# A change to a kernel

A Trainium2 kernel in raw Bass. Each change is traced through the code before it is run; then its result is given, and at the end why.

## The inputs

From the reference program:

~~~python
D_MODEL = 1024
BATCH = 1
SEQ = 512
DEPTH = 1
CHUNK = 64
CONV_K = 4
GDN_HEADS = 8
GDN_DK = 128
GDN_DV = 128
SSD_INNER = D_MODEL
SSD_HEADDIM = 64
SSD_HEADS = SSD_INNER // SSD_HEADDIM
SSD_GROUPS = 4
SSD_HPG = SSD_HEADS // SSD_GROUPS
SSD_STATE = 128
RET_HEADS = 4
RET_DK = 128
RET_DV = 256
ROPE_BASE = 10000.0
N_BRANCH = 3
MEM_LEN = 256
XA_HEADS = 4
XA_DH = D_MODEL // XA_HEADS
N_EXPERTS = 16
N_EXPERT_GROUPS = 4
EXPERTS_PER_GROUP = N_EXPERTS // N_EXPERT_GROUPS
TOP_K = 2
D_EXPERT = 512
MOE_BLOCK = 128
DN_ALPHA = (2 * DEPTH) ** 0.25
DN_BETA = (8 * DEPTH) ** -0.25
LN_EPS = 1e-5
RMS_EPS = 1e-6
GDN_QKV = 2 * GDN_HEADS * GDN_DK + GDN_HEADS * GDN_DV
SSD_XBC = SSD_INNER + 2 * SSD_GROUPS * SSD_STATE
SPLIT_SIZES = (GDN_QKV, GDN_HEADS * GDN_DV, GDN_HEADS, GDN_HEADS,
               SSD_XBC, SSD_INNER, SSD_HEADS,
               RET_HEADS * RET_DK, RET_HEADS * RET_DK, RET_HEADS * RET_DV, RET_HEADS * RET_DV,
               N_BRANCH * D_MODEL)
~~~

The reference program's inputs, by name, type and shape:

~~~text
x: float32 [1, 512, 1024]
mem: float32 [1, 256, 1024]
mix_w_in: float32 [1, 1024, 13344]
gdn_conv_w: float32 [1, 4, 3072]
gdn_a_log: float32 [1, 8]
gdn_dt_bias: float32 [1, 8]
gdn_norm_w: float32 [1, 128]
ssd_conv_w: float32 [1, 4, 2048]
ssd_conv_b: float32 [1, 2048]
ssd_a_log: float32 [1, 16]
ssd_dt_bias: float32 [1, 16]
ssd_d: float32 [1, 16]
ssd_norm_w: float32 [1, 1024]
w_proj_gdn: float32 [1, 1024, 1024]
w_proj_ssd: float32 [1, 1024, 1024]
w_proj_ret: float32 [1, 1024, 1024]
mix_w_out: float32 [1, 1024, 1024]
ln_mix_g: float32 [1, 1024]
ln_mix_b: float32 [1, 1024]
xa_w_q: float32 [1, 1024, 1024]
xa_w_k: float32 [1, 1024, 1024]
xa_w_v: float32 [1, 1024, 1024]
xa_w_o: float32 [1, 1024, 1024]
ln_xa_g: float32 [1, 1024]
ln_xa_b: float32 [1, 1024]
router_w: float32 [1024, 16]
router_b: float32 [16]
moe_w_gate: float32 [1, 16, 1024, 512]
moe_w_up: float32 [1, 16, 1024, 512]
moe_w_down: float32 [1, 16, 512, 1024]
ln_moe_g: float32 [1, 1024]
ln_moe_b: float32 [1, 1024]
~~~

## The kernel

This version passes the check below. Parts that the changes do not touch are left out, as marked.

~~~python
import concourse.bass as bass
from concourse import mybir
from contextlib import ExitStack
import numpy as np
D = 1024
S = 512
P = 128
KT = D // P
NT = S // P
GH = 8
SG, SR = 4, 4
SH = SG * SR
RH = 4
NE = 16
F = 512
MEM = 256
# ... lines 17 to 24 left out
C_SX, C_SB, C_SC, C_SZ, C_SDT = 4112, 5136, 5648, 6160, 7184
C_RQ, C_RK, C_RV, C_RG, C_GATE = 7200, 7712, 8224, 9248, 10272
K_ID, K_U, K_L, K_ONE, K_NEG, K_MASK = 0, 128, 256, 384, 512, 640
K_RDEC = K_MASK + LEVELS * 128
K_RKW = K_RDEC + RH * 128
K_RCUM = K_RKW + RH
K_COS = K_RCUM + RH
K_SIN = K_COS + NT * 64
# ... lines 33 to 35 left out
K_END = K_TOK + NT
# ... lines 37 to 65 left out
    def __init__(self, eng, sem, per, turn=0, base=0):
        self.eng, self.sem, self.n, self.per, self.turn, self.base = eng, sem, 0, per, turn, base
# ... lines 68 to 73 left out
def program(nc, t, out, x2_dram, y_dram):
    f32, f32r, bf16, i32 = mybir.dt.float32, mybir.dt.float32r, mybir.dt.bfloat16, mybir.dt.int32
    ALU, ACT, AX = mybir.AluOpType, mybir.ActivationFunctionType, mybir.AxisListType
    ds = bass.ds
    ctx = ExitStack()
    with ctx:
        def sb(name, shape, dt=f32):
            return ctx.enter_context(nc.sbuf_tensor(name, shape, dt))
        def sem(name):
            return ctx.enter_context(nc.semaphore(name))
# ... lines 84 to 87 left out
        cst = sb("cst", [P, K_END])
# ... lines 89 to 98 left out
        half = sb("half", [P, 40])
# ... lines 100 to 110 left out
        yT, ylo = pair(ctx, "yT", [P, 3, KT, S])
        upper = ExitStack()
        def ub_(name, shape, dt=f32):
            return upper.enter_context(nc.sbuf_tensor(name, shape, dt))
        xT, xlo = pair(upper, "xT", [P, KT, S])
# ... lines 116 to 118 left out
        ring, ringlo = pair(mid, "ring", [P, 6, KT, P])
        psum = [ctx.enter_context(nc.psum_tensor(f"bank{i}", [P, 512], f32)) for i in range(8)]
# ... lines 121 to 123 left out
        g_ready = [sem(f"gemm_ready{i}") for i in range(2)]
        g_free = [sem(f"gemm_free{i}") for i in range(2)]
        hi_ready = [sem(f"weight_hi{i}") for i in range(2)]
        lo_ready = [sem(f"weight_lo{i}") for i in range(2)]
# ... lines 128 to 132 left out
        def sem(name):
            phase_sems.append(nc.alloc_semaphore(name=name))
            return phase_sems[-1]
# ... lines 136 to 141 left out
        def w_cols(w, c0, n):
            return w[:, ds(c0, n)].rearrange("(k p) c -> p k c", p=P)
# ... lines 144 to 150 stand in the diff
                    splits[b] += splits_per * turns
                self.base, self.us = list(units), list(uses)
                for b in range(2):
                    units[b] += per * turns
                for j in range(2 * per):
                    uses[j] += turns
            def count(self, j, i):
                return i * self.per + (self.base[j % 2] + j // 2 + 1)
            def wait_ready(self, eng, j, i):
                eng.wait_ge(g_ready[j % 2], self.count(j, i))
            def wait_read(self, eng, j, i):
                eng.wait_ge(g_free[j % 2], i * self.per + (self.base[j % 2] + j // 2 + 2))
            def load_first(self, sp_, j):
# ... lines 164 to 169 stand in the diff
            def begin(self, pe, j, i):
                pe.wait_ge(w_loaded[j], (i + (self.us[j] + 1)) * 16)
                pe.wait_ge(g_free[j % 2], self.count(j, i))
            def features(self, pe, j, i, rhs, k0=0, k1=KT, cols=S):
                if k0 == 0:
                    self.begin(pe, j, i)
                for k in range(k0, k1):
                    ins = nc.tensor.matmul(psum[j % 2][:, 0:cols], ring[:, j, k, :], rhs[:, k, :], start=(k == 0), stop=(k == KT - 1))
                if k1 == KT:
# ... lines 179 to 201 stand in the diff
                for n in range(n0, n1):
                    for k in range(KT):
                        ins = nc.tensor.matmul(psum[j % 2][:, n * P:(n + 1) * P], lhs[:, k, n * P:(n + 1) * P], ring[:, j, k, :],
                                               start=(k == 0), stop=(k == KT - 1))
                if n1 == last:
                    ins.then_inc(g_ready[j % 2], 1)
        def in_turns(eng, turns, body):
            with eng.Fori(0, turns - 1) as i:
                body(i, True)
# ... lines 211 to 224 stand in the diff
            sm = c2.enter_context(nc.sbuf_tensor("sm", [P, 12, NT, 24], f32))
# ... lines 226 to 232 stand in the diff
                def _(sp_):
                    sp_.dma_start(cst[:, :], t["consts"]).then_inc(s_cst, 16)
# ... lines 235 to 245 left out
                    for j in range(6):
                        ret_g.load_first(sp_, j)
# ... lines 248 to 253 stand in the diff
                    pe.wait_ge(s_x, 16 * NT)
                    for k in range(KT):
                        if k >= 4:
                            pe.wait_ge(s_xtf, k - 3)
# ... lines 258 to 276 left out
                def _(dve):
# ... lines 278 to 311 left out
                    dve.wait_ge(s_sm, 2)
                    link(nc.vector.tensor_copy(z, cum_ps))
                    nc.vector.tensor_tensor(v, tot_ps, z, ALU.subtract).then_inc(s_cum, 1)
                    dve.wait_ge(s_a, 7)
# ... lines 316 to 321 stand in the diff
# ... lines 322 to 329 left out
# ... lines 330 to 337 stand in the diff
# ... lines 338 to 343 left out
            q_ = {n_: sem("r_" + n_) for n_ in names}
            g = ret_g
            with nc.Block() as block:
                @block.sync
                def _(sp_):
                    in_turns(sp_, RH, lambda i, more: [g.load_next(sp_, j, i) for j in range(6)] if more else None)
                    for j in range(6):
                        g.wait_ready(sp_, j, RH - 1)
                        ssd_g.load_first(sp_, j)
# ... lines 353 to 362 stand in the diff
                        pe.wait_ge(q_["tokT_done"], i * 3 + 3)
                        for n in range(NT):
# ... lines 365 to 379 stand in the diff
                            c = slice(n * P, (n + 1) * P)
                            bank, c0 = psum[6 + n // 2], (n % 2) * 256
                            if n:
                                nc.tensor.matmul(bank[:, c0:c0 + 256], qdT[:, c], St[:, n - 1, :], start=True, stop=False)
# ... lines 384 to 398 stand in the diff
                    def body(i, more):
# ... lines 400 to 441 stand in the diff
# ... lines 442 to 481 left out
        with ExitStack() as c2:
            def b2(name, shape, dt=f32):
                return c2.enter_context(nc.sbuf_tensor("s_" + name, shape, dt))
            acc, th, fm = b2("acc", [P, 4, S]), b2("th", [P, 4, S]), b2("fm", [P, 4, S])
# ... lines 486 to 492 stand in the diff
            names = ("conv_acc conv_th conv_fm fm_done cv zh_done zt_done sz_done tok_psum tok_done lla_ready dec_psum dec_ready score_psum m_done "
                     "v_done vk_done kv_psum st state y_psum yw sq_done rs_in rs_out on_ready oT_psum y_done").split()
            q_ = {n_: sem("s_" + n_) for n_ in names}
            g = ssd_g
            with nc.Block() as block:
                @block.sync
                def _(sp_):
                    in_turns(sp_, SG, lambda i, more: [g.load_next(sp_, j, i) for j in range(6)] if more else None)
                    for j in range(4):
                        g.wait_ready(sp_, j, SG - 1)
                        gdn_g.load_first(sp_, j)
                @block.tensor
                def _(pe):
# ... lines 506 to 514 left out
                    def body(i, more):
# ... lines 516 to 524 left out
                        for n in range(NT):
# ... lines 526 to 542 stand in the diff
# ... lines 543 to 549 left out
# ... lines 550 to 556 stand in the diff
                                ins = nc.tensor.transpose(psum[2 + a][:, n * P:(n + 1) * P], vk[:, n, a * P:(a + 1) * P], ident)
# ... lines 558 to 567 stand in the diff
                    def conv(j, i):
                        ch = (i * 2, i * 2 + 1, i + 8, i + 12)[j]
                        g.wait_ready(act, j, i)
                        nc.scalar.activation(acc[:, j, :], psum[j % 2][:, :], ACT.Identity, scale=cw_s[:, 3, ds(ch, 1)], bias=cb_s[:, ds(ch, 1)]).then_inc(q_["conv_acc"], 1)
                        g.wait_read(act, j, i)
                        nc.scalar.activation(th[:, j, :], acc[:, j, :], ACT.Tanh).then_inc(q_["conv_th"], 1)
                    def body(i, more):
                        for j, dst in enumerate((xs[:, :, 0, :], xs[:, :, 1, :], bt[:, :, :])):
# ... lines 576 to 593 stand in the diff
                                                 scale=nw_s[:, ds(i * 2 + a, 1)]).then_inc(q_["y_done"], 1)
# ... lines 595 to 611 stand in the diff
                    return ap.rearrange("p n (r c) -> p n r c", r=4)
                @block.vector
                def _(dve):
# ... lines 615 to 678 left out
                    for j in range(4):
# ... lines 680 to 685 stand in the diff
                return c2.enter_context(nc.sbuf_tensor("g_" + name, shape, dt))
# ... lines 687 to 690 left out
            kn, kb, kbe, kd = [b2(n_, [P, NT, P]) for n_ in ("kn", "kb", "kbe", "kd")]
            qn, qd, vb = [b2(n_, [P, NT, P]) for n_ in ("qn", "qd", "vb")]
            knT, kbT, qnT, qdT = [b2(n_, [P, S]) for n_ in ("knT", "kbT", "qnT", "qdT")]
            lla, dec = b2("lla", [P, NT, P]), b2("dec", [P, S])
# ... lines 695 to 703 left out
            q_ = {n_: sem("g_" + n_) for n_ in names}
            g = gdn_g
            with nc.Block() as block:
                @block.sync
                def _(sp_):
                    in_turns(sp_, GH, lambda i, more: [g.load_next(sp_, j, i) for j in range(4)] if more else None)
                    for j in range(4):
                        g.wait_ready(sp_, j, GH - 1)
                        mrg_g[0].load_first(sp_, j)
                @block.tensor
                def _(pe):
# ... lines 715 to 840 left out
                    def body(i, more):
                        nc.gpsimd.tensor_tensor(lla[:, :, :], cst[:, K_L:K_L + P].unsqueeze(1).to_broadcast([P, NT, P]),
                                                la[:, :, ds(i, 1)].to_broadcast([P, NT, P]), ALU.mult).then_inc(q_["lla_ready"], 1)
                        pool.wait_ge(q_["rs_in"], i * 2 + 1)
                        nc.gpsimd.tensor_tensor(rs[:, 0:8], ssq[:, 0:8], half[:, 0:8], ALU.pow).then_inc(q_["rs_out"], 1)
                        pool.wait_ge(q_["score_done"], i * 2 + 1)
                        for l in range(1, LEVELS):
                            nc.gpsimd.tensor_tensor(v3(Cl[:, l - 1, :]), v3(AT[:, :]), cst[:, K_MASK + l * P:K_MASK + (l + 1) * P].unsqueeze(1).to_broadcast([P, NT, P]),
                                                    ALU.mult).then_inc(q_["cl_ready"], 1)
                        pool.wait_ge(q_["rs_in"], i * 2 + 2)
                        nc.gpsimd.tensor_tensor(rs[:, 8:12], ssq[:, 8:12], half[:, 0:4], ALU.pow).then_inc(q_["rs_out"], 1)
# ... lines 852 to 954 left out
        with ExitStack() as c2:
            def b2(name, shape, dt=f32):
                return c2.enter_context(nc.sbuf_tensor("m_" + name, shape, dt))
# ... lines 958 to 971 left out
            with nc.Block() as block:
# ... lines 973 to 989 left out
                        def body(i, first):
                            for j in range(4):
                                if j % 2 == 0:
                                    g.features3(pe, j, i, hi, xhi, xlo, rhs_split=(lambda k: pe.wait_ge(q_["x_lo"], k + 1)) if first and b == j == 0 else None)
                                else:
                                    g.features3(pe, j, i, hi, yhi[:, b % 2], ylo[:, b], rhs_split=(lambda k: pe.wait_ge(q_["y_lo"], b * KT + k + 1)) if first and j == 1 else None)
# ... lines 996 to 999 left out
                def _(act):
# ... lines 1001 to 1010 stand in the diff
                        g = mrg_g[b]
                        def body(i, more):
                            for j in range(4):
                                g.wait_ready(act, j, i)
                                if j % 2 == 0:
# ... lines 1016 to 1022 stand in the diff
                @block.vector
                def _(dve):
                    def y_lo(b, k):
                        n_ = k + b * KT + 1
                        dve.wait_ge(q_["y_hi"], n_)
                        if isinstance(k, int):
                            whole, low, high = yT[:, b, k, :], ylo[:, b, k, :], yhi[:, b % 2, k, :]
# ... lines 1030 to 1040 stand in the diff
                        g = mrg_g[b]
                        def body(i, more):
                            for j in range(4):
                                if j % 2:
# ... lines 1045 to 1047 left out
                                    nc.vector.scalar_tensor_tensor(out=pr[:, :] if b else tile, in0=gt[:, j // 2, :], scalar=1.0, in1=psum[1][:, :],
                                                                   op0=ALU.add, op1=ALU.mult).then_inc(g_free[1], 1)
                                    if b:
                                        g.wait_read(dve, j, i)
                                        nc.vector.tensor_tensor(tile, tile, pr[:, :], ALU.add).then_inc(q_["m_done"], 1)
# ... lines 1053 to 1059 stand in the diff
        wide.append(pair(mid, "wide1", [P, KT, F]))
        rows = mid.enter_context(nc.sbuf_tensor("rows", [P, 2, D], f32))
        def norm_rows(dve, stats, mv, var, rs, n, rs_in, rs_out, nsem, grow, brow, ready, done):
# ... lines 1063 to 1076 left out
                def b2(name, shape, dt=f32):
                    return c2.enter_context(nc.sbuf_tensor(f"{tag}_{name}", shape, dt))
# ... lines 1079 to 1082 left out
                v_hi, v_lo = [[sem(f"{tag}_w_{n_}{h}") for h in range(2)] for n_ in ("hi", "lo")]
# ... lines 1084 to 1175 left out
        with ExitStack() as c2:
            def b2(name, shape, dt=f32):
                return c2.enter_context(nc.sbuf_tensor("x_" + name, shape, dt))
# ... lines 1179 to 1186 left out
            q_ = {n_: sem("x_" + n_) for n_ in names}
            g = xa_g
            SC = (D // XH) ** -0.5
            with nc.Block() as block:
# ... lines 1191 to 1242 left out
                def _(act):
# ... lines 1244 to 1256 left out
                    def body(i, more):
                        act.wait_ge(q_["nb_done"], i + 1)
                        for n in range(NT):
# ... lines 1260 to 1290 stand in the diff
                    for k2 in range(4):
                        dve.wait_ge(q_["mem_hi"], k2 + 1)
                        nc.vector.tensor_tensor(memlo[:, 2 * k2:2 * k2 + 2, :].rearrange("p k m -> p (k m)"), psum[2 + k2][:, :],
                                                memhi[:, 2 * k2:2 * k2 + 2, :].rearrange("p k m -> p (k m)").bitcast(f32), ALU.subtract).then_inc(q_["mem_done"], 1)
                    def body(i, more):
# ... lines 1296 to 1302 left out
                        dve.wait_ge(q_["ri_done"], i + 1)
# ... lines 1304 to 1312 stand in the diff
# ... lines 1313 to 1323 left out
            def b2(name, shape, dt=f32):
                return c2.enter_context(nc.sbuf_tensor("q_" + name, shape, dt))
# ... lines 1326 to 1336 left out
            lg_psum, e_done, oh_done, rk_psum, list_in, list_psum, chain, x2_st = [sem("q_" + n_) for n_ in
                ("logit_psum", "e_done", "oh_done", "rank_psum", "list_in", "list_psum", "chain", "x2_stored")]
# ... lines 1339 to 1463 left out
            def b2(name, shape, dt=f32):
                return c2.enter_context(nc.sbuf_tensor("e_" + name, shape, dt))
# ... lines 1466 to 1479 left out
            def split_hi(act, s, part, u, q):
                act.wait_ge(s[f"{parts_in[part]}{u}"], (q + 1) * 16)
                for c in range(CH):
                    nc.scalar.activation(chunk(whi[(1 - u, u, u)[part]], c), chunk(w[u][:, part], c), ACT.Copy).then_inc(s["w_hi"], 1)
            def split_lo(dve, s, part, u, first):
                for c in range(CH):
                    dve.wait_ge(s["w_hi"], first + (c + 1))
                    nc.vector.tensor_tensor(chunk(wlo[u][:, part], c), chunk(w[u][:, part], c), chunk(whi[(1 - u, u, u)[part]], c).bitcast(f32),
                                            ALU.subtract).then_inc(s["w_lo"], 1)
# ... lines 1489 to 1531 left out
                    nc.vector.tensor_tensor(xglo[:, 4 * a:4 * a + 4, :], v3(psum[a][:, :]), xghi[:, 4 * a:4 * a + 4, :].bitcast(f32), ALU.subtract).then_inc(s["xT_done"], 1)
# ... lines 1533 to 1574 left out
                        sp_.sem_inc(main["turn"], 1)
# ... lines 1576 to 1580 left out
                            sp_.sem_inc(main["turn"], 1)
                            load_expert(sp_, w[u], i * 2 + (u + 2), 0, main[f"gate_in{u}"])
                            sp_.wait_ge(main["up_psum"], m + 1)
                            sp_.sem_inc(main["turn"], 1)
                            load_expert(sp_, w[u], i * 2 + (u + 2), 1, main[f"up_in{u}"])
                            sp_.wait_ge(main["y_psum"], m * 2 + 2)
                            sp_.sem_inc(main["turn"], 1)
# ... lines 1588 to 1600 left out
                            sp_.sem_inc(over["turn"], 1)
                            sp_.dma_start(y_dram[ds(j * P + NE * P, P), :], ye[:, 0, :]).then_inc(over["stored0"], 16)
                            sp_.wait_ge(over["stored0"], (j + 2) * 16)
                            sp_.sem_inc(over["turn"], 1)
# ... lines 1605 to 1609 left out
                        pool.sem_inc(s["turn"], 1)
# ... lines 1611 to 1627 left out
                            pool.sem_inc(over["turn"], 1)
# ... lines 1629 to 1718 left out
            def b2(name, shape, dt=f32):
                return c2.enter_context(nc.sbuf_tensor("c_" + name, shape, dt))
# ... lines 1721 to 1789 left out
~~~

## The check

Each version is built for the chip and then run in the instruction-level simulator with its race detector on. The run must end, and the outputs must be finite and agree with the reference within bounds. A version can fail by a data race, a semaphore race, a deadlock, NaN or inf, wrong values, a read of memory that it has not written, or a refusal by the build. The simulator fills memory that was never written with NaN and refuses most reads of bytes that still belong to an earlier tile.

## Change 1, to the kernel above

~~~diff
--- before.py
+++ after.py
@@ -144,7 +144,8 @@
         def v3(ap, n=NT):
             return ap.rearrange("p (n c) -> p n c", n=n)
         class Products:
-            def __init__(self, per, cols, turns, splits_per=0):
+            def __init__(self, per, cols, turns, splits_per=0, joint=()):
+                self.joint = joint
                 self.per, self.cols, self.turns, self.splits_per = per, cols, turns, splits_per
                 self.split_base = list(splits)
                 for b in range(2):
@@ -164,6 +165,8 @@
                 sp_.dma_start(ring[:, j], self.cols(j, 0)).then_inc(w_loaded[j], 16)
             def load_next(self, sp_, j, i):
                 src = self.cols(j, i + 1)
+                if j in self.joint:
+                    self.wait_ready(sp_, j ^ 1, i)
                 self.wait_ready(sp_, j, i)
                 sp_.sem_inc(sp_turn, 1)
                 sp_.dma_start(ring[:, j], src).then_inc(w_loaded[j], 16)
@@ -179,23 +182,32 @@
                     ins.then_inc(g_ready[j % 2], 1)
             def split_count(self, j, i):
                 return i * self.splits_per + (self.split_base[j % 2] + j // 2 + 1)
-            def split_hi(self, act, j, i, hi, used):
+            def split_hi(self, act, j, i, hi):
                 act.wait_ge(w_loaded[j], (i + (self.us[j] + 1)) * 16)
-                if used is not None:
-                    used[0].wait_ready(act, used[1], used[2])
-                nc.scalar.activation(hi[j % 2], ring[:, j], ACT.Copy).then_inc(hi_ready[j % 2], 1)
-            def split_lo(self, dve, j, i, hi):
-                dve.wait_ge(hi_ready[j % 2], self.split_count(j, i))
-                nc.vector.tensor_tensor(ringlo[:, j], ring[:, j], hi[j % 2].bitcast(f32), ALU.subtract).then_inc(lo_ready[j % 2], 1)
+                nc.scalar.activation(hi[j % len(hi)], ring[:, j], ACT.Copy).then_inc(hi_ready[j % 2], 1)
+            def split_lo(self, eng, unit, j, i, hi):
+                eng.wait_ge(hi_ready[j % 2], self.split_count(j, i))
+                unit.tensor_tensor(ringlo[:, j], ring[:, j], hi[j % len(hi)].bitcast(f32), ALU.subtract).then_inc(lo_ready[j % 2], 1)
             def features3(self, pe, j, i, hi, rhs_hi, rhs_lo, cols=S, rhs_split=None):
                 pe.wait_ge(lo_ready[j % 2], self.split_count(j, i))
                 pe.wait_ge(g_free[j % 2], self.count(j, i))
                 for k in range(KT):
                     if rhs_split:
                         rhs_split(k)
-                    for m, (a, b) in enumerate(((hi[j % 2][:, k, :], rhs_hi), (hi[j % 2][:, k, :], rhs_lo), (ringlo[:, j, k, :], rhs_hi))):
+                    for m, (a, b) in enumerate(((hi[j % len(hi)][:, k, :], rhs_hi), (hi[j % len(hi)][:, k, :], rhs_lo), (ringlo[:, j, k, :], rhs_hi))):
                         ins = nc.tensor.matmul(psum[j % 2][:, 0:cols], a, b[:, k, :], start=(k + m == 0), stop=(k == KT - 1 and m == 2))
                 ins.then_inc(g_ready[j % 2], 1)
+            def pair_tokens3(self, pe, j, half, i, hi2, x_hi, x_lo):
+                if half == 0:
+                    for b in range(2):
+                        pe.wait_ge(lo_ready[b], self.split_count(j + b, i))
+                pe.wait_ge(g_free[half], self.count(j + half, i))
+                for n in (2 * half, 2 * half + 1):
+                    bank = psum[half][:, (n % 2) * 256:(n % 2) * 256 + 256].rearrange("p (a c) -> p a c", a=2)
+                    for k in range(KT):
+                        for m, (a, b) in enumerate(((x_hi, hi2), (x_hi, ringlo[:, j:j + 2]), (x_lo, hi2))):
+                            ins = nc.tensor.matmul(bank, a[:, k, n * P:(n + 1) * P], b[:, :, k, :], start=(k + m == 0), stop=(k == KT - 1 and m == 2))
+                ins.then_inc(g_ready[half], 1)
             def tokens(self, pe, j, i, lhs, n0=0, n1=NT, last=NT):
                 if n0 == 0:
                     self.begin(pe, j, i)
@@ -211,14 +223,15 @@
             body(turns - 1, False)
         def cols_of(*firsts):
             return lambda j, i: w_cols(w_in, i * firsts[j][1] + firsts[j][0], P)
-        ret_g = Products(3, cols_of((C_RQ, P), (C_RK, P), (C_RV, 256), (C_RV + P, 256), (C_RG, 256), (C_RG + P, 256)), RH)
-        ssd_g = Products(3, cols_of((C_SX, 256), (C_SX + P, 256), (C_SB, P), (C_SC, P), (C_SZ, 256), (C_SZ + P, 256)), SG)
+        ret_g = Products(3, cols_of((C_RQ, P), (C_RK, P), (C_RV, 256), (C_RV + P, 256), (C_RG, 256), (C_RG + P, 256)), RH, 3, (0, 1, 2, 3))
+        ssd_g = Products(3, cols_of((C_SX, 256), (C_SX + P, 256), (C_SB, P), (C_SC, P), (C_SZ, 256), (C_SZ + P, 256)), SG, 3, (4, 5))
         gdn_g = Products(2, cols_of((C_GQKV, P), (C_GQKV + 1024, P), (C_GQKV + 2048, P), (C_GZ, P)), GH)
         projs = [t["w_proj_gdn"][0], t["w_proj_ssd"][0], t["w_proj_ret"][0]]
         mrg_g = [Products(2, lambda j, i, b=b: w_cols(projs[b], i * 256 + (j // 2) * P, P) if j % 2 else w_cols(w_in, i * 256 + (C_GATE + b * D + (j // 2) * P), P),
                           KT // 2, 2) for b in range(3)]
         xw = [t["xa_w_q"][0], t["xa_w_k"][0], t["xa_w_v"][0]]
         xa_g = Products(3, lambda j, i: w_cols(xw[j // 2], i * 256 + (j % 2) * P, P), XH, 2)
+        xsplit = ylo[:, 0]
         with ExitStack() as c2:
             x_tok = xres
             wsm = c2.enter_context(nc.sbuf_tensor("wsm", [P, KT, 32], f32))
@@ -226,7 +239,7 @@
             bsm = c2.enter_context(nc.sbuf_tensor("bsm", [P, 2, NT, 8], f32))
             nea = c2.enter_context(nc.sbuf_tensor("nea", [P, 24], f32))
             s_x, s_cst, s_par = sem("x_in"), sem("cst_in"), sem("par_in")
-            s_xt, s_xtf, s_sm = sem("xT_psum"), sem("xT_done"), sem("small_psum")
+            s_xt, s_xtf, s_sm, s_xhi, s_xlo = sem("xT_psum"), sem("xT_done"), sem("small_psum"), sem("x_hi"), sem("x_lo")
             s_v, s_a, s_cum, s_half = sem("in_dve"), sem("in_act"), sem("cum_psum"), sem("half_set")
             with nc.Block() as block:
                 @block.sync
@@ -248,6 +261,10 @@
                 @block.gpsimd
                 def _(pool):
                     nc.gpsimd.memset(half[:, :], -0.5).then_inc(s_half, 1)
+                    pool.wait_ge(s_sm, 1)
+                    for k in range(KT):
+                        pool.wait_ge(s_xhi, k + 1)
+                        nc.gpsimd.tensor_tensor(xlo[:, k, :], xT[:, k, :], xsplit[:, k, :].bitcast(f32), ALU.subtract).then_inc(s_xlo, 1)
                 @block.tensor
                 def _(pe):
                     pe.wait_ge(s_cst, 16)
@@ -316,6 +333,9 @@
                     nc.vector.tensor_tensor(becum[:, :, :], beta[:, :, :], ecum[:, :, 0:8], ALU.mult)
                 @block.scalar
                 def _(act):
+                    for k in range(KT):
+                        act.wait_ge(s_xtf, k + 1)
+                        nc.scalar.activation(xsplit[:, k, :], xT[:, k, :], ACT.Copy).then_inc(s_xhi, 1)
                     act.wait_ge(s_v, 3)
                     nc.scalar.activation(sm[:, 3], sm[:, 2], ACT.Exp).then_inc(s_a, 1)
                     nc.scalar.activation(bsm[:, 1], bsm[:, 0], ACT.Exp).then_inc(s_a, 1)
@@ -330,8 +350,12 @@
         with ExitStack() as c2:
             def b2(name, shape, dt=f32):
                 return c2.enter_context(nc.sbuf_tensor("r_" + name, shape, dt))
-            t1, t2 = b2("t1", [P, NT, 2, 64]), b2("t2", [P, NT, 2, 64])
-            qr, kr, qd, kd = [b2(n_, [P, NT, P]) for n_ in ("qr", "kr", "qd", "kd")]
+            t1, t2 = b2("t1", [P, 2, 4, 64]), b2("t2", [P, 2, 4, 64])
+            qk = b2("qk", [P, NT, 2, P])
+            qr, kr = qk[:, :, 0, :], qk[:, :, 1, :]
+            qd, kd = b2("qd", [P, NT, P]), b2("kd", [P, NT, P])
+            hi6 = b2("hi", [P, 6, KT, P], f32r)
+            hi = [hi6[:, j] for j in range(6)]
             kT, qT, qdT, M = [b2(n_, [P, S]) for n_ in ("kT", "qT", "qdT", "M")]
             v = b2("v", [P, NT, 2, P])
             gh, gt, sg = b2("gh", [P, 2, S]), b2("gt", [P, 2, S]), b2("sg", [P, 2, S])
@@ -353,10 +377,11 @@
                 @block.tensor
                 def _(pe):
                     def body(i, more):
-                        g.tokens(pe, 2, i, xT)
+                        for half in range(2):
+                            g.pair_tokens3(pe, 2, half, i, hi6[:, 2:4], xsplit, xlo)
                         pe.wait_ge(q_["y_done"], i * 2)
                         for j, src in enumerate((kr, qr, qd)):
-                            pe.wait_ge(q_["rot_done"], i * 3 + (2, 1, 3)[j])
+                            pe.wait_ge(q_["rot_done"], i * 5 + (4, 4, 5)[j])
                             for n in range(NT):
                                 ins = nc.tensor.transpose(psum[2 + j][:, n * P:(n + 1) * P], src[:, n, :], ident)
                             ins.then_inc(q_["tokT_psum"], 1)
@@ -365,15 +390,14 @@
                             c = slice(n * P, (n + 1) * P)
                             ins = nc.tensor.matmul(psum[2][:, c], kT[:, c], qT[:, c], start=True, stop=True)
                         ins.then_inc(q_["score_psum"], 1)
-                        g.tokens(pe, 3, i, xT)
-                        g.features(pe, 4, i, xT)
+                        g.features3(pe, 4, i, hi, xsplit, xlo)
                         pe.wait_ge(q_["v_done"], i * 2 + 2)
                         pe.wait_ge(q_["kd_done"], i + 1)
                         for n in range(NT - 1):
                             bank, c0 = psum[3 + n // 2], (n % 2) * 256
                             ins = nc.tensor.matmul(bank[:, c0:c0 + 256], kd[:, n, :], v[:, n].rearrange("p a c -> p (a c)"), start=True, stop=True)
                         ins.then_inc(q_["kv_psum"], 1)
-                        g.features(pe, 5, i, xT)
+                        g.features3(pe, 5, i, hi, xsplit, xlo)
                         pe.wait_ge(q_["m_done"], i + 1)
                         pe.wait_ge(q_["state"], i * 3 + 3)
                         for n in range(NT):
@@ -384,15 +408,15 @@
                             ins = nc.tensor.matmul(bank[:, c0:c0 + 256], M[:, c], v[:, n].rearrange("p a c -> p (a c)"), start=(n == 0), stop=True)
                         ins.then_inc(q_["o_psum"], 1)
                         if more:
-                            g.tokens(pe, 0, i + 1, xT)
-                            g.tokens(pe, 1, i + 1, xT)
+                            for half in range(2):
+                                g.pair_tokens3(pe, 0, half, i + 1, hi6[:, 0:2], xsplit, xlo)
                         pe.wait_ge(q_["on_ready"], i + 1)
                         for a in range(2):
                             for n in range(NT):
                                 ins = nc.tensor.transpose(psum[3 + a][:, n * P:(n + 1) * P], on[:, n, a, :], ident)
                             ins.then_inc(q_["oT_psum"], 1)
-                    g.tokens(pe, 0, 0, xT)
-                    g.tokens(pe, 1, 0, xT)
+                    for half in range(2):
+                        g.pair_tokens3(pe, 0, half, 0, hi6[:, 0:2], xsplit, xlo)
                     in_turns(pe, RH, body)
                 @block.scalar
                 def _(act):
@@ -400,42 +424,57 @@
                         for j, (dst, sc) in enumerate(((kT, P ** -0.5), (qT, 1.0), (qdT, 1.0))):
                             act.wait_ge(q_["tokT_psum"], i * 3 + (j + 1))
                             nc.scalar.activation(dst[:, :], psum[2 + j][:, :], ACT.Copy, scale=sc).then_inc(q_["tokT_done"], 1)
+                        for j in range(4, 6):
+                            g.split_hi(act, j, i, hi)
                         for a in range(2):
                             g.wait_ready(act, 2 + a, i)
-                            nc.scalar.activation(v[:, :, a, :], v3(psum[a][:, :]), ACT.Copy).then_inc(g_free[a], 1)
+                            nc.scalar.activation(v[:, 2 * a:2 * a + 2].rearrange("p n a c -> p (n a c)"), psum[a][:, :], ACT.Copy).then_inc(g_free[a], 1)
                             g.wait_read(act, 2 + a, i)
                             act.sem_inc(q_["v_done"], 1)
+                        if more:
+                            for j in range(2):
+                                g.split_hi(act, j, i + 1, hi)
                         for a in range(2):
                             g.wait_ready(act, 4 + a, i)
                             if a == 0:
                                 act.wait_ge(q_["y_done"], i * 2)
                             nc.scalar.activation(gh[:, a, :], psum[a][:, :], ACT.Copy, scale=0.5).then_inc(q_["gh_done"], 1)
                             nc.scalar.activation(gt[:, a, :], psum[a][:, :], ACT.Tanh, scale=0.5).then_inc(g_free[a], 1)
+                        if more:
+                            for j in range(2, 4):
+                                g.split_hi(act, j, i + 1, hi)
+                    for j in range(4):
+                        g.split_hi(act, j, 0, hi)
                     in_turns(act, RH, body)
                 @block.gpsimd
                 def _(pool):
-                    with pool.Fori(0, RH) as i:
+                    def body(i, more):
+                        for j, turn in ((4, i), (5, i), (0, i + 1), (1, i + 1), (2, i + 1), (3, i + 1)):
+                            if more or j >= 4:
+                                g.split_lo(pool, nc.gpsimd, j, turn, hi)
                         pool.wait_ge(q_["rs_in"], i + 1)
                         nc.gpsimd.tensor_tensor(rs[:, :], var[:, :], half[:, 0:NT], ALU.pow).then_inc(q_["rs_out"], 1)
+                    for j in range(4):
+                        g.split_lo(pool, nc.gpsimd, j, 0, hi)
+                    in_turns(pool, RH, body)
                 @block.vector
                 def _(dve):
-                    cos = cst[:, K_COS:K_COS + NT * 64].rearrange("p (n c) -> p n c", n=NT).unsqueeze(2).to_broadcast([P, NT, 2, 64])
-                    sin = cst[:, K_SIN:K_SIN + NT * 64].rearrange("p (n c) -> p n c", n=NT).unsqueeze(2).to_broadcast([P, NT, 2, 64])
-                    def rotate(j, i):
-                        dst = (qr, kr)[j]
-                        g.wait_ready(dve, j, i)
-                        ps = psum[j][:, :].rearrange("p (n a c) -> p n a c", n=NT, a=2)
-                        nc.vector.tensor_tensor(t1[:, :, :, :], ps, cos, ALU.mult).then_inc(q_["rot"], 1)
-                        nc.vector.tensor_tensor(t2[:, :, :, :], ps, sin, ALU.mult).then_inc(g_free[j], 1)
-                        g.wait_read(dve, j, i)
-                        dve.wait_ge(q_["rot"], i * 4 + (2 * j + 1))
-                        nc.vector.tensor_tensor(dst[:, :, 0:64], t1[:, :, 0, :], t2[:, :, 1, :], ALU.subtract).then_inc(q_["rot"], 1)
-                        nc.vector.tensor_tensor(dst[:, :, 64:128], t1[:, :, 1, :], t2[:, :, 0, :], ALU.add).then_inc(q_["rot_done"], 1)
-                        dve.wait_ge(q_["rot_done"], i * 3 + (j + 1))
-                        dve.wait_ge(q_["rot"], i * 4 + (2 * j + 2))
+                    cos, sin = [cst[:, c:c + NT * 64].rearrange("p (n c) -> p n c", n=NT) for c in (K_COS, K_SIN)]
+                    def rotate(b, i):
+                        g.wait_ready(dve, b, i)
+                        n = slice(2 * b, 2 * b + 2)
+                        ps = psum[b][:, :].rearrange("p (n a c) -> p n a c", n=2, a=4)
+                        for tmp, table, done in ((t1, cos, q_["rot"]), (t2, sin, g_free[b])):
+                            nc.vector.tensor_tensor(tmp[:, :, :, :], ps, table[:, n].unsqueeze(2).to_broadcast([P, 2, 4, 64]), ALU.mult).then_inc(done, 1)
+                        g.wait_read(dve, b, i)
+                        dve.wait_ge(q_["rot"], i * 2 + (b + 1))
+                        a1, a2 = [x_[:, :, :, :].rearrange("p n (j a) c -> p n j a c", j=2) for x_ in (t1, t2)]
+                        nc.vector.tensor_tensor(qk[:, n, :, 0:64], a1[:, :, :, 0, :], a2[:, :, :, 1, :], ALU.subtract).then_inc(q_["rot_done"], 1)
+                        nc.vector.tensor_tensor(qk[:, n, :, 64:128], a1[:, :, :, 1, :], a2[:, :, :, 0, :], ALU.add).then_inc(q_["rot_done"], 1)
+                        dve.wait_ge(q_["rot_done"], i * 5 + (2 * b + 2))
                     def decayed(i):
-                        nc.vector.tensor_scalar(qd[:, :, :], qr[:, :, :], cst[:, ds(i + K_RCUM, 1)], None, ALU.mult).then_inc(q_["rot_done"], 1)
-                        nc.vector.tensor_scalar(kd[:, :, :], kr[:, :, :], cst[:, ds(i + K_RKW, 1)], P ** -0.5, ALU.mult, ALU.mult).then_inc(q_["kd_done"], 1)
+                        nc.vector.tensor_scalar(qd[:, :, :], qr, cst[:, ds(i + K_RCUM, 1)], None, ALU.mult).then_inc(q_["rot_done"], 1)
+                        nc.vector.tensor_scalar(kd[:, :, :], kr, cst[:, ds(i + K_RKW, 1)], P ** -0.5, ALU.mult, ALU.mult).then_inc(q_["kd_done"], 1)
                     def body(i, more):
                         dve.wait_ge(q_["score_psum"], i + 1)
                         nc.vector.tensor_tensor(v3(M[:, :]), v3(psum[2][:, :]), cst[:, ds(i * P + K_RDEC, P)].unsqueeze(1).to_broadcast([P, NT, P]),
@@ -486,7 +525,10 @@
             zh, zt, sz = b2("zh", [P, NT, 2, P]), b2("zt", [P, NT, 2, P]), b2("sz", [P, NT, 2, P])
             xs, bt = b2("xs", [P, NT, 2, P]), b2("bt", [P, NT, P])
             v, vk, y = b2("v", [P, NT, 256]), b2("vk", [P, NT, 256]), b2("y", [P, NT, 256])
-            lla, dec, M = b2("lla", [P, SR, NT, P]), b2("dec", [P, SR, S]), b2("M", [P, SR, S])
+            lla, dec = b2("lla", [P, SR, NT, P]), b2("dec", [P, SR, S])
+            M = dec
+            hi2 = b2("hi", [P, 2, KT, P], f32r)
+            hi = [hi2[:, b] for b in range(2)]
             St, ts = b2("St", [P, 3, 256]), b2("ts", [P, 2, 256])
             yi = b2("yi", [P, 3, 256])
             ssq, rs = b2("ssq", [P, NT]), b2("rs", [P, NT])
@@ -526,17 +568,16 @@
                             c = slice(n * P, (n + 1) * P)
                             ins = nc.tensor.matmul(psum[5][:, c], fm[:, 2, c], fm[:, 3, c], start=True, stop=True)
                         ins.then_inc(q_["score_psum"], 1)
-                        g.tokens(pe, 4, i, xT, 0, 2)
+                        g.pair_tokens3(pe, 4, 0, i, hi2, xsplit, xlo)
                         decays(i, 2)
                         decays(i, 3)
-                        g.tokens(pe, 4, i, xT, 2, 4)
                         pe.wait_ge(q_["tok_done"], i * 3 + 3)
                         pe.wait_ge(q_["vk_done"], i + 1)
                         for n in range(NT - 1):
                             bank, c0 = psum[2 + n // 2], (n % 2) * 256
                             ins = nc.tensor.matmul(bank[:, c0:c0 + 256], bt[:, n, :], vk[:, n, :], start=True, stop=True)
                         ins.then_inc(q_["kv_psum"], 1)
-                        g.tokens(pe, 5, i, xT)
+                        g.pair_tokens3(pe, 4, 1, i, hi2, xsplit, xlo)
                         pe.wait_ge(q_["m_done"], i * 4 + 4)
                         for n in range(NT):
                             for r in range(SR):
@@ -550,7 +591,7 @@
                         ins.then_inc(q_["y_psum"], 1)
                         if more:
                             for j in range(2):
-                                g.features(pe, j, i + 1, xT)
+                                g.features3(pe, j, i + 1, hi, xsplit, xlo)
                         pe.wait_ge(q_["on_ready"], i + 1)
                         for a in range(2):
                             for n in range(NT):
@@ -558,10 +599,10 @@
                             ins.then_inc(q_["oT_psum"], 1)
                         if more:
                             for j in range(2, 4):
-                                g.features(pe, j, i + 1, xT)
+                                g.features3(pe, j, i + 1, hi, xsplit, xlo)
                         pe.wait_ge(q_["y_done"], i * 2 + 2)
                     for j in range(4):
-                        g.features(pe, j, 0, xT)
+                        g.features3(pe, j, 0, hi, xsplit, xlo)
                     in_turns(pe, SG, body)
                 @block.scalar
                 def _(act):
@@ -576,18 +617,24 @@
                             act.wait_ge(q_["tok_psum"], i * 3 + (j + 1))
                             nc.scalar.activation(dst, v3(psum[2 + j][:, :]), ACT.Copy).then_inc(q_["tok_done"], 1)
                         for r in range(SR):
+                            if r < 2:
+                                g.split_hi(act, 4 + r, i, hi)
                             act.wait_ge(q_["dec_psum"], i * 4 + (r + 1))
                             nc.scalar.activation(dec[:, r, :], psum[6 + r % 2][:, :], ACT.Exp).then_inc(q_["dec_ready"], 1)
                         for a in range(2):
                             g.wait_ready(act, 4 + a, i)
-                            nc.scalar.activation(zh[:, :, a, :], v3(psum[a][:, :]), ACT.Copy, scale=0.5).then_inc(q_["zh_done"], 1)
-                            nc.scalar.activation(zt[:, :, a, :], v3(psum[a][:, :]), ACT.Tanh, scale=0.5).then_inc(g_free[a], 1)
-                        if more:
+                            nc.scalar.activation(zh[:, 2 * a:2 * a + 2].rearrange("p n a c -> p (n a c)"), psum[a][:, :], ACT.Copy, scale=0.5).then_inc(q_["zh_done"], 1)
+                            nc.scalar.activation(zt[:, 2 * a:2 * a + 2].rearrange("p n a c -> p (n a c)"), psum[a][:, :], ACT.Tanh, scale=0.5).then_inc(g_free[a], 1)
+                        if more:
+                            g.split_hi(act, 0, i + 1, hi)
+                            g.split_hi(act, 1, i + 1, hi)
                             conv(0, i + 1)
+                            g.split_hi(act, 2, i + 1, hi)
                         act.wait_ge(q_["yw"], i * 7 + 7)
                         nc.scalar.activation(v[:, :, :], y[:, :, :], ACT.Square).then_inc(q_["sq_done"], 1)
                         if more:
                             conv(1, i + 1)
+                            g.split_hi(act, 3, i + 1, hi)
                         for a in range(2):
                             act.wait_ge(q_["oT_psum"], i * 2 + (a + 1))
                             nc.scalar.activation(yT[:, 1, ds(i * 2 + a, 1), :].rearrange("p a c -> p (a c)"), psum[2 + a][:, :], ACT.Copy,
@@ -595,17 +642,32 @@
                         if more:
                             conv(2, i + 1)
                             conv(3, i + 1)
+                    g.split_hi(act, 0, 0, hi)
+                    g.split_hi(act, 1, 0, hi)
                     for j in range(4):
                         conv(j, 0)
+                        if j < 2:
+                            g.split_hi(act, j + 2, 0, hi)
                     in_turns(act, SG, body)
                 @block.gpsimd
                 def _(pool):
-                    with pool.Fori(0, SG) as i:
+                    def body(i, more):
                         for r in range(SR):
                             nc.gpsimd.tensor_tensor(lla[:, r], cst[:, K_L:K_L + P].unsqueeze(1).to_broadcast([P, NT, P]),
                                                     la[:, :, ds(i * 4 + (8 + r), 1)].to_broadcast([P, NT, P]), ALU.mult).then_inc(q_["lla_ready"], 1)
+                        for j in (4, 5):
+                            g.split_lo(pool, nc.gpsimd, j, i, hi)
+                        if more:
+                            for j in range(2):
+                                g.split_lo(pool, nc.gpsimd, j, i + 1, hi)
                         pool.wait_ge(q_["rs_in"], i + 1)
                         nc.gpsimd.tensor_tensor(rs[:, :], ssq[:, :], half[:, 0:NT], ALU.pow).then_inc(q_["rs_out"], 1)
+                        if more:
+                            for j in range(2, 4):
+                                g.split_lo(pool, nc.gpsimd, j, i + 1, hi)
+                    for j in range(4):
+                        g.split_lo(pool, nc.gpsimd, j, 0, hi)
+                    in_turns(pool, SG, body)
                 def heads(ap):
                     return ap.unsqueeze(3).to_broadcast([P, ap.shape[1], 4, 64])
                 def r4(ap):
@@ -680,6 +742,8 @@
                         conv(j, 0)
                         silu(j, 0)
                     in_turns(dve, SG, body)
+                    for k in range(KT):
+                        nc.vector.tensor_tensor(xT[:, k, :], xsplit[:, k, :].bitcast(f32), xlo[:, k, :].bitcast(f32), ALU.add)
         end_phase()
         with ExitStack() as c2:
             def b2(name, shape, dt=f32):
@@ -1001,10 +1065,10 @@
                     def y_hi(b, k):
                         nc.scalar.activation(yhi[:, b % 2, k if isinstance(k, int) else ds(k, 1), :] if isinstance(k, int) else yhi[:, b % 2, ds(k, 1), :].rearrange("p a c -> p (a c)"),
                                              yT[:, b, k, :] if isinstance(k, int) else yT[:, b, ds(k, 1), :].rearrange("p a c -> p (a c)"), ACT.Copy).then_inc(q_["y_hi"], 1)
-                    mrg_g[0].split_hi(act, 0, 0, hi, None)
+                    mrg_g[0].split_hi(act, 0, 0, hi)
                     for k in range(KT):
                         nc.scalar.activation(xhi[:, k, :], xT[:, k, :], ACT.Copy).then_inc(q_["x_hi"], 1)
-                    mrg_g[0].split_hi(act, 1, 0, hi, None)
+                    mrg_g[0].split_hi(act, 1, 0, hi)
                     for k in range(KT):
                         y_hi(0, k)
                     for b in range(3):
@@ -1016,7 +1080,7 @@
                                     nc.scalar.activation(gt[:, j // 2, :], psum[0][:, :], ACT.Tanh, scale=0.5).then_inc(g_free[0], 1)
                                 nxt = following(b, j, i, more)
                                 if nxt:
-                                    nxt[0].split_hi(act, nxt[1], nxt[2], hi, None)
+                                    nxt[0].split_hi(act, nxt[1], nxt[2], hi)
                                 if b < 2 and j >= 2:
                                     y_hi(b + 1, i * 2 + (j - 2))
                         in_turns(act, MT, body)
@@ -1030,11 +1094,11 @@
                         else:
                             whole, low, high = [ap.rearrange("p a c -> p (a c)") for ap in (yT[:, b, ds(k, 1), :], ylo[:, b, ds(k, 1), :], yhi[:, b % 2, ds(k, 1), :])]
                         nc.vector.tensor_tensor(low, whole, high.bitcast(f32), ALU.subtract).then_inc(q_["y_lo"], 1)
-                    mrg_g[0].split_lo(dve, 0, 0, hi)
+                    mrg_g[0].split_lo(dve, nc.vector, 0, 0, hi)
                     for k in range(KT):
                         dve.wait_ge(q_["x_hi"], k + 1)
                         nc.vector.tensor_tensor(xlo[:, k, :], xT[:, k, :], xhi[:, k, :].bitcast(f32), ALU.subtract).then_inc(q_["x_lo"], 1)
-                    mrg_g[0].split_lo(dve, 1, 0, hi)
+                    mrg_g[0].split_lo(dve, nc.vector, 1, 0, hi)
                     for k in range(KT):
                         y_lo(0, k)
                     for b in range(3):
@@ -1053,7 +1117,7 @@
                                         dve.wait_ge(q_["m_done"], i * 2 + ((b - 1) * KT + j // 2 + 1))
                                 nxt = following(b, j, i, more)
                                 if nxt:
-                                    nxt[0].split_lo(dve, nxt[1], nxt[2], hi)
+                                    nxt[0].split_lo(dve, nc.vector, nxt[1], nxt[2], hi)
                                 if b < 2 and j >= 2:
                                     y_lo(b + 1, i * 2 + (j - 2))
                         in_turns(dve, MT, body)
@@ -1260,31 +1324,31 @@
                             nc.scalar.activation(pe_[:, n, :], psum[2 + n // 2][:, (n % 2) * MEM:(n % 2 + 1) * MEM], ACT.Exp, bias=nb[:, n:n + 1], scale=SC,
                                                  accum_out=sm_[:, n:n + 1]).then_inc(q_["e_done"], 1)
                         if more:
-                            g.split_hi(act, 0, i + 1, hi, None)
-                            g.split_hi(act, 1, i + 1, hi, None)
+                            g.split_hi(act, 0, i + 1, hi)
+                            g.split_hi(act, 1, i + 1, hi)
                         take(4, i)
                         take(5, i)
                         if more:
                             take(0, i + 1)
-                            g.split_hi(act, 2, i + 1, hi, None)
+                            g.split_hi(act, 2, i + 1, hi)
                         for m in range(2):
                             act.wait_ge(q_["pT_psum"], i * 2 + (m + 1))
                             nc.scalar.activation(pT[:, m, :], psum[4 + m][:, :], ACT.Copy).then_inc(q_["pT_done"], 1)
                         if more:
                             take(1, i + 1)
-                            g.split_hi(act, 3, i + 1, hi, None)
+                            g.split_hi(act, 3, i + 1, hi)
                         for c in range(2):
                             act.wait_ge(q_["o_psum"], i * 2 + (c + 1))
                             nc.scalar.activation(mT[:, ds(i * 2 + c, 1), :].rearrange("p a c -> p (a c)"), psum[6 + c][:, :], ACT.Copy).then_inc(q_["o_done"], 1)
                         if more:
                             take(2, i + 1)
                             take(3, i + 1)
-                    g.split_hi(act, 0, 0, hi, None)
-                    g.split_hi(act, 1, 0, hi, None)
+                    g.split_hi(act, 0, 0, hi)
+                    g.split_hi(act, 1, 0, hi)
                     for j in range(4):
                         take(j, 0)
                         if j < 2:
-                            g.split_hi(act, j + 2, 0, hi, None)
+                            g.split_hi(act, j + 2, 0, hi)
                     in_turns(act, XH, body)
                 @block.vector
                 def _(dve):
@@ -1304,9 +1368,9 @@
                         nc.vector.tensor_tensor(pe_[:, :, :], pe_[:, :, :], ri[:, :].unsqueeze(2).to_broadcast([P, NT, MEM]), ALU.mult).then_inc(q_["pn_done"], 1)
                         if more:
                             for j in range(4):
-                                g.split_lo(dve, j, i + 1, hi)
+                                g.split_lo(dve, nc.vector, j, i + 1, hi)
                     for j in range(4):
-                        g.split_lo(dve, j, 0, hi)
+                        g.split_lo(dve, nc.vector, j, 0, hi)
                     in_turns(dve, XH, body)
         end_phase()
         router_in = psem("router_in")
~~~

### Trace

**Step 1. The diff, hunk by hunk.**
- `Products.__init__`: new `joint`. `load_next` adds `wait_ready(sp_, j ^ 1, i)` for joint j.
- `split_hi` loses `used`; `split_lo` takes an engine and unit; hi is indexed by `j % len(hi)`. New `pair_tokens3` reads `ringlo[:, j:j+2]` and a two-slot hi, writes bank `half`, and increments `g_ready[half]`.
- `ret_g` gets 3 splits and joint (0,1,2,3); `ssd_g` gets 3 splits and joint (4,5); `xsplit = ylo[:, 0]`.
- First block: ACT writes `xsplit`, Pool writes `xlo`; new `s_xhi`, `s_xlo`.
- Retention: `t1`/`t2` reshaped, `qk`, `hi6` of six slots; PE uses pairs and `features3`; ACT and Pool split; rotation works by halves; `rot_done` goes to 5 per turn.
- SSD: `M = dec`, `hi2`; pair (4,5); `features3` for j 0 to 3; Pool splits; DVE rebuilds `xT` at the end.
- Merge and cross-attention: call signatures only.

**Step 2. Does `xlo` destroy a live `xT`?**
`pair` is left out. The added `xT[:, k, :] = xsplit + xlo` suggests that `xT` and `xlo` may share bytes, and likewise `ring` and `ringlo`. Pool waits `s_sm` at 1 and `s_xhi` at k+1 before writing `xlo[:, k]`. The second covers ACT's read of `xT[:, k]`. Whether `s_sm` = 1 covers every small product lies in left-out lines.
The rebuild in SSD comes before `end_phase()`, and later phases read `xT`. `xsplit` occupies branch 0 of the y pair, while the printed SSD write goes to `yT[:, 1]`. Nothing printed fails here.

**Step 3. Split counts in retention.**
`split_count` is i*3 + base + j//2 + 1. ACT runs 0,1,2,3 for turn 0, then 4,5, then 0,1 and 2,3 of the next turn. Even parity is therefore 0,2,4,0,2,4: with base 0, counts 1,2,3,4,5,6. Pool follows the same order. These agree.

**Step 4. Can ACT overwrite a hi slot in use in retention?**
Six slots, one per j. `split_hi(0, i+1)` waits `w_loaded[0]` for turn i+1. That load is issued after `wait_ready(1, i)` and `wait_ready(0, i)`, so both halves of pair (0,1) have completed. The joint wait closes the steady state for ring and hi alike.

**Step 5. Does the last turn have the same protection?**
`load_next` runs inside `in_turns(..., ... if more else None)`, so only for turns 0, 1 and 2 with RH = 4. Turn 3 is followed by unchanged lines:
`for j in range(6): g.wait_ready(sp_, j, RH - 1)` then `ssd_g.load_first(sp_, j)`.
`load_first` is a single line: `sp_.dma_start(ring[:, j], self.cols(j, 0)).then_inc(w_loaded[j], 16)`. It has no joint wait.
For j = 0, `wait_ready` asks `g_ready[0]` for 3*3 + 0 + 0 + 1 = 10 (base taken as 0). Increments on `g_ready[0]` per turn are pair (0,1) half 0, pair (2,3) half 0, then product 4. Number 10 is therefore half 0 of pair (0,1) at turn 3.
PE issues, in body(2): `for half in range(2): g.pair_tokens3(pe, 0, half, i + 1, hi6[:, 0:2], xsplit, xlo)`. Half 1 has its own 2*8*3 = 48 matmuls. Of these, `(x_hi, ringlo[:, j:j + 2])` reads ring slots 0 and 1 for n = 2 and 3. They come after half 0's increment, and their completion is told only by `g_ready[1]`.

**Step 6. Does something else hold SP back until half 1 ends?**
SP's previous work is `load_next(5, 2)`, which waits for product 5 of turn 2. PE runs product 5 of turn 2 before pair (0,1) of turn 3, so that wait is earlier. SP then waits for 10 and starts the DMA into `ring[:, 0]`. The wait for half 1, `wait_ready(1, 3)`, comes only at the next j, after the DMA was issued.
PE's half 1 waits `g_free[1]`, which says nothing about the DMA. So the DMA write of slot 0 and half 1's reads of `ringlo[:, 0]` are unordered, if ring and ringlo share bytes.

**Step 7. Is the sharing needed for the finding, and is it supported?**
If `ringlo` were separate bytes, the DMA would hit only `ring`, whose last readers (the splits) precede `lo_ready`, which PE waited for. The race therefore rests on aliasing. Evidence in the printed lines: SSD's closing loop recomputes `xT` from `xsplit` and `xlo`, pointless unless writing `xlo` replaced `xT`. Also, the added `joint` wait in `load_next` would be less needed with separate storage. The definition of `pair` itself is left out, so this is a strong inference.

**Step 8. Same pattern for pair (2,3).**
At j = 2, SP waits 3*3 + 1 + 1 = 11, half 0 of pair (2,3) at turn 3, and loads slot 2 while half 1 may be reading slots 2 and 3. Slots 1 and 3 wait for half 1 and are safe. Slots 4 and 5 use `features3` and are safe.

**Step 9. SSD hand-over.**
GDN first loads slots 0 to 3 only, after products 0 to 3 at SG-1, each a single `features3`. The pair (4,5) slots are not loaded there. No fault.

**Step 10. SSD hi with two slots.**
`split_hi(2, 0)` follows `conv(0)`, which has `wait_ready(0)`; j = 3 follows `conv(1)`. `split_hi(4)` follows convs 2 and 3. `split_hi(0, i+1)` follows the ready waits for 4 and 5, both halves. All are closed by those waits.

**Step 11. Banks, rotation, `M = dec`.**
Two n groups per bank run one after the other; the PSUM page says a first matmul clears bits and leaves data, so n = 0's finished result survives n = 1. Each output is 256 columns, inside one bank. Rotation counts: `rot` 2 per turn, `rot_done` 4 + 1; PE waits 4, 4, 5. ACT's next `dec` waits `dec_psum` of the next turn, which PE issues after this turn's y matmuls.

**Step 12. Weighing.**
Build legality shows no break, and the engine orders show no cycle. The fault met first is the ret-to-SSD hand-over: DMA into ring slots 0 and 2 with only half of a joint product awaited. Nothing orders it on any schedule. A data race is forecast.

Verdict before the run: it fails with a data race (chance of passing: 7 in 100).

### Result

The version failed with a data race.

~~~text
RaceCondition: Single-core race (core 0)
WRITE(ring) without proper synchronization with prior op READ(ring_lo) which is PE instruction #936, but this WRITE is only synchronized with PE instructions through #934. The current op is SDMA packets on HWDGE queue of SP (qSPDynamicHW) engines 0,1,2,3,4,5,6,7,8,9,10,11,12,13,14,15 (#38 on engine 0).
Prior Instruction I-752 :  PE Matmult out=[dt.float32@bank1_set:[[512, 128], [1, 256]]] in=[dt.float32r@ring_lo_set:[[6144, 128], [1024, 2], [1, 128]], dt.float32r@yT_lo_set+256:[[12288, 128], [1, 128]]] start_tensor_calc=False stop_tensor_calc=False tile_size=(128, 128) tile_position=(0, 0) 
Current Instruction I-372 :  SP DMACopy wait:S[gemm_ready0]>=10 out=[dt.float32@ring_set:[[6144, 128], [128, 8], [1, 128]]] in=[dt.float32@in_mix_w_in_set+4112:[[13344, 128], [1708032, 8], [1, 128]]] queue=qSPDynamicHW mode=Copy oob_is_err=True cce_op=AluOpType.bypass single_packet=False ant_dge_precooked=True  update:S[w_loaded0]+=16
~~~

## Trying a fix

Step 5 found this: the SP copy waiting only `S[gemm_ready0]>=10` is slot 0's `ssd_g.load_first`, and the PE read of `ring_lo` into bank1 is half 1. The hand-over needs the partner wait for every joint slot, which also cures slot 2 (step 8).

~~~diff
--- before.py
+++ after.py
@@ -373,4 +373,6 @@
                     in_turns(sp_, RH, lambda i, more: [g.load_next(sp_, j, i) for j in range(6)] if more else None)
                     for j in range(6):
+                        if j in g.joint:
+                            g.wait_ready(sp_, j ^ 1, RH - 1)
                         g.wait_ready(sp_, j, RH - 1)
                         ssd_g.load_first(sp_, j)
~~~

For slots 0 and 1 SP now waits for 10 on both `g_ready` semaphores, for slots 2 and 3 for 11, so both halves have read the slots. PE needs no SSD load to reach those counts, so no cycle appears, and no count or space changes. The remaining risk is a second fault in SSD, in left-out DVE lines around `M = dec` or `zh`, which the first stop hid. Chance of passing: 85 in 100.

The patched version passed the check.

The run confirms that the partner wait removes the race and that no further fault shows in the simulator; the patched version was not run on a chip. The patch cures the fault. It puts the loads into slots 0 and 2 after half 1, which reads `ringlo` there; for slots 1 and 3 the added wait is redundant, since PE signals half 0 first. Slot 2's wait was not tested alone. The risk forecast for left-out SSD lines did not show.

## Why change 1 failed

The rule is in the code and the message: a slot is free only after its last reader. In the kernel before, `tokens` incremented `g_ready[j % 2]` after its last read of slot j, and no other product read that slot, so the unchanged wait sufficed.

A chip would be exposed too: the Trainium skill's architecture page says that engines synchronize only through semaphores, and up to 16 matmuls of half 1, those with m = 1 that read `ringlo`, could meet overwritten weights (not run).

The trace in hindsight. Steps 5 and 6 decided it, and these points of theirs hold: the threshold, half 0 as its source, and no earlier SP wait that covers half 1. Only step 5's words "told only by `g_ready[1]`" are too narrow: PE increments that follow half 1, such as number 11 on `g_ready[0]`, tell of it as well, but number 10 does not.

Step 7 inferred that `ring` and `ringlo` share bytes, since `pair` is left out; the message settles that, and also the base of 0 that step 5 assumed. Step 2 rests on left-out waits for `xT`, and step 11 partly on left-out `decays` calls.

Step 8's second place, slot 2 at threshold 11, recounts correctly. The message does not name it; the patched version mends it with the same added wait.

To carry over. When a change makes one product read two buffer slots and signal in two halves, check every reload of those slots, including the hand-over to the next phase's first loads, for a wait that covers the later half's last read.
